# Per-column-half step orders for the up and down projections, with a fifth seven-product pair in the second half of down

A Trainium2 kernel in Tile, reviewed for correctness before it was run.

## The reference

~~~python
import math
import jax, jax.numpy as jnp
from jax import lax
import numpy as np
D_MODEL = 2048
BATCH = 1
SEQ = 256
DEPTH = 2
MIX_WIDTH = D_MODEL
GLA_HEADS = 8
GLA_DV = (MIX_WIDTH // 2) // GLA_HEADS
GLA_DK = GLA_DV // 2
GLA_GATE_RANK = 16
GLA_GATE_TAU = 16.0
GLA_CHUNK = 64
SB_HEADS = 8
SB_DH = (MIX_WIDTH // 2) // SB_HEADS
SB_BLOCK = 128
D_FF = 4 * D_MODEL
EPS = 1e-6
COL_SIZES = (
    GLA_HEADS * GLA_DK,
    GLA_HEADS * GLA_DK,
    GLA_HEADS * GLA_DV,
    GLA_HEADS * GLA_DV,
    GLA_GATE_RANK,
    SB_HEADS * SB_DH,
    SB_HEADS * SB_DH,
    SB_HEADS * SB_DH,
)
D_IN = sum(COL_SIZES)
COL_SPLITS = tuple(int(v) for v in np.cumsum(COL_SIZES)[:-1])
kernel_name = "hybrid_gla_stickbreaking_parallel_heads"
def rms_norm(x, g):
    xf = x.astype(jnp.float32)
    y = xf * lax.rsqrt(jnp.mean(xf * xf, axis=-1, keepdims=True) + EPS)
    return (y * g.astype(jnp.float32)).astype(x.dtype)
def split_heads(t, n_heads):
    b, s, _ = t.shape
    return t.reshape(b, s, n_heads, -1).transpose(0, 2, 1, 3)
def gla_chunked(q, k, v, log_a):
    b_, h_, t_, dk = q.shape
    dv = v.shape[-1]
    n = t_ // GLA_CHUNK
    f32 = jnp.float32
    q = q.astype(f32).reshape(b_, h_, n, GLA_CHUNK, dk) * (dk ** -0.5)
    k = k.astype(f32).reshape(b_, h_, n, GLA_CHUNK, dk)
    v = v.astype(f32).reshape(b_, h_, n, GLA_CHUNK, dv)
    g = log_a.astype(f32).reshape(b_, h_, n, GLA_CHUNK, dk)
    bcum = jnp.cumsum(g, axis=3)
    b_last = bcum[:, :, :, -1:, :]
    q_e = q * jnp.exp(bcum)
    k_e = k * jnp.exp(-bcum)
    causal = jnp.tril(jnp.ones((GLA_CHUNK, GLA_CHUNK), dtype=bool))
    scores = jnp.einsum('bhncd,bhnsd->bhncs', q_e, k_e)
    scores = jnp.where(causal, scores, 0.0)
    o_intra = jnp.einsum('bhncs,bhnse->bhnce', scores, v)
    k_dec = k * jnp.exp(b_last - bcum)
    u = jnp.einsum('bhncd,bhnce->bhnde', k_dec, v)
    decay = jnp.exp(b_last[:, :, :, 0, :])
    def step(state, inp):
        d, uu = inp
        return d[..., None] * state + uu, state
    s0 = jnp.zeros((b_, h_, dk, dv), f32)
    _, s_prev = lax.scan(step, s0, (jnp.moveaxis(decay, 2, 0), jnp.moveaxis(u, 2, 0)))
    s_prev = jnp.moveaxis(s_prev, 0, 2)
    o_inter = jnp.einsum('bhncd,bhnde->bhnce', q_e, s_prev)
    return (o_intra + o_inter).reshape(b_, h_, t_, dv)
def stick_breaking_attention(q, k, v):
    b_, h_, t_, d = q.shape
    n_blocks = t_ // SB_BLOCK
    qf = q.astype(jnp.float32)
    kf = k.astype(jnp.float32)
    vf = v.astype(jnp.float32)
    scale = 1.0 / math.sqrt(d)
    key_pos = jnp.arange(t_)
    def one_block(i):
        start = i * SB_BLOCK
        qb = lax.dynamic_slice_in_dim(qf, start, SB_BLOCK, axis=2)
        z = jnp.einsum('bhqd,bhkd->bhqk', qb, kf) * scale
        q_pos = start + jnp.arange(SB_BLOCK)
        mask = key_pos[None, :] < q_pos[:, None]
        log_beta = jax.nn.log_sigmoid(z)
        log_1m = jnp.where(mask, jax.nn.log_sigmoid(-z), 0.0)
        suffix = lax.cumsum(log_1m, axis=3, reverse=True) - log_1m
        a = jnp.where(mask, jnp.exp(log_beta + suffix), 0.0)
        return jnp.einsum('bhqk,bhkd->bhqd', a, vf)
    out = lax.map(one_block, jnp.arange(n_blocks))
    return jnp.moveaxis(out, 0, 2).reshape(b_, h_, t_, d)
def hybrid_layer(x, attn_norm, w_in, w_gate_up, b_gate, gla_out_norm,
                 sb_q_norm, sb_k_norm, sb_out_norm, w_o, mlp_norm, w_up, w_down):
    b_, s_, _ = x.shape
    h = rms_norm(x, attn_norm)
    proj = jnp.einsum('bsd,de->bse', h, w_in)
    g_q, g_k, g_v, g_gate, g_lr, s_q, s_k, s_v = jnp.split(proj, COL_SPLITS, axis=-1)
    gate_logits = jnp.einsum('bsr,re->bse', g_lr, w_gate_up) + b_gate
    log_a = jax.nn.log_sigmoid(gate_logits.astype(jnp.float32)) / GLA_GATE_TAU
    o_gla = gla_chunked(split_heads(g_q, GLA_HEADS), split_heads(g_k, GLA_HEADS),
                        split_heads(g_v, GLA_HEADS), split_heads(log_a, GLA_HEADS))
    o_gla = rms_norm(o_gla.transpose(0, 2, 1, 3), gla_out_norm).astype(x.dtype)
    o_gla = o_gla * jax.nn.silu(g_gate.reshape(b_, s_, GLA_HEADS, GLA_DV))
    o_gla = o_gla.reshape(b_, s_, GLA_HEADS * GLA_DV)
    sq = rms_norm(split_heads(s_q, SB_HEADS), sb_q_norm)
    sk = rms_norm(split_heads(s_k, SB_HEADS), sb_k_norm)
    o_sb = stick_breaking_attention(sq, sk, split_heads(s_v, SB_HEADS))
    o_sb = rms_norm(o_sb.transpose(0, 2, 1, 3), sb_out_norm).astype(x.dtype)
    o_sb = o_sb.reshape(b_, s_, SB_HEADS * SB_DH)
    mixed = jnp.concatenate([o_gla, o_sb], axis=-1)
    x = x + jnp.einsum('bse,ed->bsd', mixed, w_o)
    hm = rms_norm(x, mlp_norm)
    up = jnp.square(jax.nn.relu(jnp.einsum('bsd,df->bsf', hm, w_up)))
    return x + jnp.einsum('bsf,fd->bsd', up, w_down)
def setup_inputs(seed: int = 0) -> dict:
    key = jax.random.key(seed)
    ks = jax.random.split(key, 16)
    f32 = jnp.float32
    nrm = lambda k, shape, s: jax.random.normal(k, shape, f32) * s
    gain = lambda k, shape: 1.0 + 0.02 * jax.random.normal(k, shape, f32)
    return {
        "x": jax.random.normal(ks[0], (BATCH, SEQ, D_MODEL), f32),
        "attn_norm": gain(ks[1], (DEPTH, D_MODEL)),
        "w_in": nrm(ks[2], (DEPTH, D_MODEL, D_IN), D_MODEL ** -0.5),
        "w_gate_up": nrm(ks[3], (DEPTH, GLA_GATE_RANK, GLA_HEADS * GLA_DK), GLA_GATE_RANK ** -0.5),
        "b_gate": nrm(ks[4], (DEPTH, GLA_HEADS * GLA_DK), 0.1),
        "gla_out_norm": gain(ks[5], (DEPTH, GLA_DV)),
        "sb_q_norm": gain(ks[6], (DEPTH, SB_DH)),
        "sb_k_norm": gain(ks[7], (DEPTH, SB_DH)),
        "sb_out_norm": gain(ks[8], (DEPTH, SB_DH)),
        "w_o": nrm(ks[9], (DEPTH, MIX_WIDTH, D_MODEL), MIX_WIDTH ** -0.5),
        "mlp_norm": gain(ks[10], (DEPTH, D_MODEL)),
        "w_up": nrm(ks[11], (DEPTH, D_MODEL, D_FF), D_MODEL ** -0.5),
        "w_down": nrm(ks[12], (DEPTH, D_FF, D_MODEL), D_FF ** -0.5),
    }
def reference(x, attn_norm, w_in, w_gate_up, b_gate, gla_out_norm, sb_q_norm,
              sb_k_norm, sb_out_norm, w_o, mlp_norm, w_up, w_down):
    for l in range(DEPTH):
        x = hybrid_layer(x, attn_norm[l], w_in[l], w_gate_up[l], b_gate[l], gla_out_norm[l],
                         sb_q_norm[l], sb_k_norm[l], sb_out_norm[l], w_o[l],
                         mlp_norm[l], w_up[l], w_down[l])
    return x
_drawn_inputs = setup_inputs
def setup_inputs(seed=0):
    import zlib
    import numpy as np
    out = dict(_drawn_inputs(seed))
    spreads = {}
    factors = {'b_gate': 2.973,
     'gla_out_norm': 6.064,
     'sb_q_norm': 7.746,
     'sb_k_norm': 8.0,
     'sb_out_norm': 3.82}
    for name, (base, spread) in spreads.items():
        noise = np.random.default_rng([zlib.crc32(name.encode()), seed]).standard_normal(out[name].shape)
        drawn = base * np.exp(spread * noise) if base else spread * noise
        out[name] = __import__('jax').numpy.asarray(drawn.astype(out[name].dtype))
    for name, factor in factors.items():
        out[name] = (out[name] * factor).astype(out[name].dtype)
    return out
~~~

## The kernel before

This version passed the check below.

Parts that the change does not touch are left out, as marked.

~~~python
import heapq
import math
from contextlib import ExitStack, nullcontext
import concourse.bass as bass
import concourse.tile as tile
from concourse import mybir
from concourse._compat import with_exitstack
from concourse.masks import make_identity
F32 = mybir.dt.float32
F32R = mybir.dt.float32r
BF16 = mybir.dt.bfloat16
AF = mybir.ActivationFunctionType
ALU = mybir.AluOpType
AX = mybir.AxisListType
P = 128
EPS = 1e-6
WARM0, WARM1, WARM2, WARM3 = 10, 2, 3, 1
T2 = 5
NORMS = 4
EARLY = 0.0
ROWS = ("iv", "qk", "ik", "sq")
BIG = ("up", "down") + ROWS
UNITS = {
    "up": ([0, 1, 0, 1, 3, 1, 1, 3, 2, 2, 3, 3, 4, 4, 5, 5, 5, 5, 6, 6, 6, 6, 7, 7], (1, 3, 5, 6), (2, 7)),
    "down": ([0, 1, 0, 1, 3, 1, 1, 3, 2, 2, 3, 3, 4, 4, 5, 5, 5, 5, 6, 6, 6, 6, 7, 7], (1, 3, 5, 6), (2, 7)),
    "iv": ([0, 0, 1, 3, 1, 2, 2, 1, 1, 3, 4, 4, 5, 5, 5, 6, 5, 6, 6, 6, 7, 7], (1, 5, 6), (2, 7)),
    "qk": ([0, 1, 1, 1, 0, 3, 1, 3, 3, 2, 4, 2, 3, 4, 5, 4, 4, 5, 5, 5, 6, 6, 6, 6, 7, 7], (1, 3, 4, 5, 6), (2, 7)),
    "ik": ([0, 1, 1, 1, 0, 3, 1, 3, 3, 2, 4, 2, 3, 4, 5, 4, 4, 5, 5, 5, 6, 6, 6, 6, 7, 7], (1, 3, 4, 5, 6), (2, 7)),
    "sq": ([0, 1, 1, 1, 0, 3, 1, 3, 3, 2, 4, 2, 3, 4, 5, 4, 4, 5, 5, 5, 6, 6, 6, 6, 7, 7], (1, 3, 4, 5, 6), (2, 7)),
    (-1, "sq"): ([0, 1, 0, 1, 3, 1, 1, 3, 2, 2, 3, 3, 4, 4, 5, 5, 5, 5, 6, 6, 6, 6, 7, 7], (1, 3, 5, 6), (2, 7)),
    ("o", 0): ([4, 4, 5, 6, 0, 6, 0, 5, 1, 1, 7, 1, 0, 1, 0, 3, 2, 7, 2, 3], (0, 1), (5, 7)),
    ("o", 1): ([4, 0, 4, 0, 1, 0, 1, 1, 0, 5, 1, 5, 6, 2, 6, 2, 2, 3, 3, 3, 2, 3, 7, 7], (0, 1, 2, 3), (5, 7)),
    (1, "o", 0): ([4, 6, 4, 0, 6, 0, 0, 5, 1, 5, 1, 0, 1, 2, 1, 2, 7, 7, 3, 3], (0, 1), (5, 7)),
    (1, "o", 1): ([4, 0, 4, 0, 1, 1, 0, 0, 1, 5, 1, 6, 2, 5, 6, 2, 3, 2, 3, 3, 2, 3, 7, 7], (0, 1, 2, 3), (5, 7)),
}
SEEDED = {("o", 1): (2, 4, 3, 8), "down": (2, 4, 3, 8), (1, "down", 3, 1): ()}
FASTU = UNITS["up"][1]
FASTD = UNITS["down"][1]
FASTR = UNITS["qk"][1]
FASTO0 = UNITS["o", 0][1]
FASTO = UNITS["o", 1][1]
KEPT = tuple(i for i in FASTO if i not in FASTO0)
NEAR = {(l, c): 3.5 for l in range(2) for c in (1024, 1280, 1536, 1792, 2048, 2560)}
SOON = (("k", 0),)
ACTS = 17
MM, TR, V2, V1, A2, A1 = 0.227, 0.108, 1.15, 0.61, 1.0, 0.55
LAND, ADD = 7.0, 6.0
RING, LOWS, ADDS, RAWS = 5, 4, 2, 5
NX = {"sxh": len(FASTU), "sx": max(len(FASTD), len(FASTO))}
DEPTH = 2
D = 2048
T = 256
NT = T // P
KT = D // P
DFF = 4 * D
H = 8
DK = 64
DV = 128
CHUNK = 64
RANK = 16
GATE_TAU = 16.0
NEG = -1e30
C_GQ, C_GK, C_GV, C_GG = 0, 512, 1024, 2048
C_LR = 3072
C_SQ, C_SK, C_SV = 3088, 4112, 5136
class Plan:
    GAP = 0.06
    SAME = {"DVE": 0.115, "ACT": 0.06}
    CALM = 0.5
# ... lines 70 to 88 left out
    def flat(deps):
        out = []
        for d in deps:
            out.extend(Plan.flat(d) if isinstance(d, (list, tuple)) else [d])
        return [d for d in out if d]
    def add(self, engine, length, fn, *deps, lag=0.0):
        self.pieces.append(Plan.Piece(engine, length, fn, Plan.flat(deps), lag))
        return self.pieces[-1]
    def aside(self, length, fn, *deps):
        p = self.add("PE", length, fn, *deps)
        p.apart = True
        return p
    def take(self, kind, piece):
        hold = Plan.Hold(kind)
        piece.takes.append(hold)
# ... lines 104 to 108 left out
    def run(self, stock):
# ... lines 110 to 135 left out
        }
        free = dict.fromkeys(("PE", "SP", "POOL", "DVE", "ACT", "NONE"), 0.0)
        left = {p: len(p.deps) for p in self.pieces}
        at = dict.fromkeys(self.pieces, 0.0)
        ready = {"DVE": [], "ACT": [], "NONE": [], "APART": []}
        pool = {k: list(v) for k, v in stock.items()}
        order, events, count = [], [], 0
        for p in self.pieces:
            if not p.deps:
# ... lines 145 to 162 left out
        while events:
# ... lines 164 to 174 left out
            for e in free:
# ... lines 176 to 184 left out
                for h in p.takes:
                    h.m = pool[h.kind].pop(0)
                order.append(p)
                free[e] = now + p.length
                heapq.heappush(events, (free[e], count, None))
# ... lines 190 to 198 left out
                for u in p.users:
# ... lines 200 to 204 left out
                    if not left[u]:
                        heapq.heappush(events, (at[u], count, u))
                        count += 1
        assert len(order) == len(self.pieces)
        for p in order:
            if p.fn:
                p.fn()
# ... lines 212 to 230 left out
):
    nc = tc.nc
    PSUM = bass.MemoryType.PSUM
# ... lines 234 to 237 left out
    cpool = ctx.enter_context(tc.tile_pool(name="const", bufs=1, side="right"))
    xpool = ctx.enter_context(tc.tile_pool(name="resid", bufs=1, side="right"))
    apool = ctx.enter_context(tc.tile_pool(name="acts", bufs=ACTS))
    ppool = ctx.enter_context(tc.tile_pool(name="parts", bufs=4))
    wpool = ctx.enter_context(tc.tile_pool(name="weights", bufs=3, side="right"))
    tpool = ctx.enter_context(tc.tile_pool(name="temps", bufs=2, side="right"))
    spool = ctx.enter_context(tc.tile_pool(name="stats", bufs=6, side="right"))
    pools = {}
    scopes = {}
    def open_scope(space, **want):
# ... lines 248 to 250 left out
        for key, bufs in want.items():
            pools[key] = es.enter_context(
                tc.tile_pool(
# ... lines 254 to 258 left out
    def act_tile(dt, shape=(P, 4, T)):
        return apool.tile(list(shape), dt, tag="act", name=nm("act"))
    def new_bank(m):
        return pools["m"].tile([P, 512], F32, tag=f"m{m}", name=nm(f"m{m}_"))
# ... lines 263 to 266 left out
    ATT = ("wg", "ident16", "mask16", "tri", "nones", "gmask", "reset", "v4", "lr", "lrT", "ha", "hh", "hl", "hA", "on", "dec", "S", "kdz", "kd", "eg")
    MLP = ("whi5", "dlo", "sxh", "sx", "ts", "raw2")
    MANUAL = {mybir.EngineType.PE, mybir.EngineType.DVE, mybir.EngineType.Activation}
    def tmp(tag, shape, dt=F32, bufs=2):
        pool = pools["att"] if tag in ATT else pools["mlp"] if tag in MLP else tpool
        return pool.tile(list(shape), dt, tag=tag, name=nm(tag), bufs=bufs)
    open_scope("psum", m=1)
    turn_of = [0]
    def t2_tile(hold=None, shape=(P, 512)):
# ... lines 276 to 279 left out
        return tpool.tile(list(shape), F32, tag=f"t2_{m}", name=nm("t"), bufs=1)
    def stat(n):
        return spool.tile([P, n], F32, tag=f"st{n}", name=nm("st"))
    def f32(ap):
        return ap.bitcast(F32)
    ident = cpool.tile([P, P], F32, name="ident")
# ... lines 286 to 288 left out
    def new_kdz():
        kdz["t"] = tmp("kdz", [P, 3, 512], bufs=1)
        nc.gpsimd.memset(kdz["t"], 0.0)
    def build_constants(holds):
# ... lines 293 to 295 left out
        ):
            kc[key] = tmp(key, shape, dt, bufs=1)
        ident16, mask16, tri, nones, gmask, reset = (
            kc[k] for k in ("ident16", "mask16", "tri", "nones", "gmask", "reset")
# ... lines 300 to 327 left out
        new_kdz()
        kc["lrT"] = tmp("lrT", [RANK + 1, T], bufs=1)
        nc.gpsimd.memset(kc["lrT"], 1.0)
    NA = KT * DEPTH
    NB = NA + 4 * DEPTH
    graw = {}
    gcol = [cpool.tile([P, NA], F32, name="gcol_a"), cpool.tile([P, NB], F32, name="gcol_b")]
# ... lines 335 to 353 left out
    def load_gate_up(l):
        kc["wg"] = tmp("wg", [RANK + 1, 512], bufs=1)
        nc.sync.dma_start(kc["wg"][0:RANK], w_gate_up[l])
        nc.sync.dma_start(kc["wg"][RANK : RANK + 1], b_gate[l : l + 1, :])
    gqk = cpool.tile([P, DEPTH], F32, name="gqk")
    def load_small(hold):
        load_gains(1, (
            ("sq", sb_q_norm, 1), ("sk", sb_k_norm, 1), ("mlp", mlp_norm, KT),
            ("gla", gla_out_norm, 1), ("so", sb_out_norm, 1),
        ), hold)
    def finish_small():
        turn_gains(1)
        rq, rk = cols["sq"][1], cols["sk"][1]
        nc.vector.scalar_tensor_tensor(
            gqk, gcol[1][:, rq : rq + DEPTH], 1.0 / math.sqrt(DV),
            gcol[1][:, rk : rk + DEPTH], ALU.mult, ALU.mult,
        )
    xb = [xpool.tile([P, NT, 512], F32, name=f"xb{n}") for n in range(4)]
# ... lines 372 to 397 left out
        def root():
            nc.scalar.activation(y, ss, AF.Ln)
            nc.scalar.activation(y, y, AF.Exp, scale=-0.5)
        def step():
            nc.vector.tensor_tensor(t, y, y, ALU.mult)
            nc.vector.scalar_tensor_tensor(t, t, -0.5, ss, ALU.mult, ALU.mult)
            nc.vector.scalar_tensor_tensor(y, t, 1.5, y, ALU.add, ALU.mult)
        return y, (mean, root, step)
    class Operand:
        def __init__(self, key):
            self.key = key
            self.t = {}
            self.x = {}
            self.fourth = {}
            self.holds = {}
        def pair(self, i):
            self.t[i] = act_tile(F32R, (P, 2, 2, T))
            return self.t[i]
        def parts(self, k):
            t = self.t[k // 2]
            return t[:, k % 2, 0, :], t[:, k % 2, 1, :]
        def both(self, k):
            return self.t[k // 2][:, k % 2].rearrange("p a t -> p (a t)")
    def keeps(op, i):
        return op.key == "hT" or op.key == "mixed" and i in KEPT
    def fourth_at(op, i):
        return (KEPT if op.key == "mixed" else FASTR).index(i)
    def sums_of(op):
        return {"mixed": FASTO, "hT": FASTR, "hm": FASTU, "up": FASTD}[op.key]
    def forms(op, i, t, tag, hold):
        keep = keeps(op, i)
        e = []
        todo = []
        def sums():
            a11, a21, a12, a22 = (t[:, k, r * P : (r + 1) * P] for k in range(2) for r in range(2))
            n = 4 if keep else 3
            e.append(t2_tile(hold)[:, : n * P].rearrange("p (k c) -> p k c", c=P))
            s = e[0][:, 3, :] if keep else a21
            nc.vector.tensor_tensor(s, a21, a22, ALU.subtract)
            nc.vector.tensor_tensor(e[0][:, 0, :], a11, s, ALU.subtract)
            nc.vector.tensor_tensor(
                e[0][:, 1:3, :], t.rearrange("p k (r c) -> p k r c", c=P)[:, 1],
                e[0][:, :1, :].to_broadcast([P, 2, P]), ALU.subtract,
            )
        def high():
            if e:
                f = fourth_at(op, i) if keep else 0
                op.x[i] = tmp("sx" if f >= NX["sxh"] else tag, [P, 3, 2, P], F32R, bufs=NX["sx" if f >= NX["sxh"] else tag])
                todo.append((op.x[i], e[0][:, :3]))
                if keep:
                    if f > 3:
                        op.fourth[i] = tmp("sx", [P, 3, 2, P], F32R, bufs=NX["sx"])[:, :1]
                    else:
                        if "t" not in op.fourth:
                            op.fourth["t"] = act_tile(F32R, (P, 4, 2, P))
                        op.fourth[i] = op.fourth["t"][:, f : f + 1]
                    todo.append((op.fourth[i], e[0][:, 3:]))
            if i not in op.t:
                todo.append((op.pair(i), t))
            for d, src in todo:
                nc.scalar.activation(d[:, :, 0, :], src, AF.Copy)
        def low():
            for d, src in todo:
# ... lines 461 to 494 left out
    def norm_operand(op, n, key, l, between=None):
        both = [operand_parts(op, n, h2, key, l, ps_tile) for h2 in range(2)]
        got = None
        for h2, (turn, high, low, scaled) in enumerate(both):
# ... lines 499 to 502 left out
            if between and h2 == 0:
                got = between()
            if i in FASTR:
                k = FASTR.index(i)
                if k % 2 == 0:
                    turned0["t"] = act_tile(F32, (P, 2, 2, T))
                turned0[i] = turned0["t"][:, k % 2]
                after(1, lambda scaled=scaled, i=i: scaled(turned0[i]))
# ... lines 511 to 517 left out
    def new_ssq():
        return spool.tile([P, NT, 4], F32, tag="ssq", name=nm("ssq"), bufs=2)
# ... lines 520 to 523 left out
    def weight_loads(w2d, r0, c0, kt, width, fine=False, halves=1):
        raw = wpool.tile([P, kt, 2048 // kt], F32, tag="raw", name=nm("raw"))
        src = w2d[r0 : r0 + kt * P, c0 : c0 + width].rearrange("(k p) n -> p k n", p=P)
        step = 1 if fine else kt // halves
        def issue(s):
            nc.sync.dma_start(raw[:, s : s + step, :width], src[:, s : s + step, :])
        return raw, [lambda s=s: issue(s) for s in range(0, kt, step)]
    def weight_parts(w2d, r0, c0, kt, width, fine=False, halves=1, order=lambda k: None,
                     begun=None):
        full = 2048 // kt
        raw, loads = begun or weight_loads(w2d, r0, c0, kt, width, fine, halves)
        for issue in loads:
            issue()
        for s in range(2):
            hk = kt // 2
            hi = ppool.tile([P, hk, full], F32R, tag="whi", name=nm("whi"), bufs=4)
            lo = ppool.tile([P, hk, full], F32R, tag="wlo", name=nm("wlo"), bufs=4)
            step = 1 if fine else hk
            for q in range(0, hk, step):
                r = raw[:, s * hk + q : s * hk + q + step, :width]
                h = hi[:, q : q + step, :width]
                dep = order(s * hk + q)
                with tc.issue_after(dep) if dep else nullcontext():
                    newest["hi"] = nc.scalar.activation(h, r, AF.Copy).ins
# ... lines 548 to 551 left out
            yield hi, lo
    def first_unit(op, w2d, c0, width, hooks, order, ahead):
        acc = [new_bank(m) for m in (5, 7)]
        for i in range(4):
            def prep(i):
                return list(weight_parts(
                    w2d, 4 * i * P, c0, 4, width, halves=2, order=lambda k: order(i, k),
                ))
            parts = ahead
# ... lines 561 to 579 left out
    his = []
    hT = Operand("hT")
    ssq_first = new_ssq()
    load_gains(0, (("attn", attn_norm, KT),), queue=nc.scalar)
# ... lines 584 to 591 left out
    begun = weight_parts(
        w_in[0], 0, C_GV, 4, 512, fine=True, order=lambda k: his[max(1, k)],
        begun=(raw0, loads0),
    )
    def begin():
        got = next(begun)
        wait_on_x(WARM2)
        return got
    parts0 = [norm_operand(hT, 0, "attn", 0, begin)]
    parts0.append(next(begun))
    wait_on_x(WARM3)
    hooks = {}
    def next_x(n):
        load_x(n)
        with tc.issue_after(st["mm"]):
            norm_operand(hT, n, "attn", 0)
    for n, when in ((1, (0, 0)), (2, (0, 1)), (3, (1, 1))):
        hooks[when] = lambda n=n: next_x(n)
    for n in range(4):
        after((3, 5, 6, 7)[n], lambda n=n: norm_squares(n, ssq_first))
    u0 = first_unit(
        hT, w_in[0], C_GV, 512, hooks,
        lambda i, k: his[4 * i + 3], parts0,
    )
    gv0 = act_tile(F32, (P, NT, 512))
    assert not held
    open_scope("sbuf", mlp=1)
    DEEP = {"w": 3, "r": RAWS - 3, "p": 4, "q": RING - 4, "l": LOWS, "d": ADDS}
    plan = Plan()
    add, aside, take, release = plan.add, plan.aside, plan.take, plan.release
    free = {m: [] for m in range(1, 9)}
    banks = {}
    done, x_done, natural, last = {}, {}, {}, {}
    slots = {k: [] for k in DEEP}
    count = {"load": 0, "high": 0}
    opened = {"att": [], "mlp": []}
    using = {"att": [], "mlp": []}
    def kept():
        return Plan.Hold("act")
    def slot(kind):
        got = slots[kind]
# ... lines 633 to 642 left out
    def full_tile():
        return lazy(lambda: act_tile(F32, (P, NT, 512)))
    def combine(dst, a, b, op=ALU.add):
        nc.vector.tensor_tensor(dst, a, b, op)
    def vector(dst, a, b, *deps, op=ALU.add):
        return add("DVE", V1, lambda: combine(dst(), a(), b(), op), *deps)
    def squares(n, ss):
        p = add("ACT", 2 * A1, lambda: norm_squares(n, ss(), hold), x_done[n])
        hold = take("t2", p)
        release(hold, p)
        return p
    def norm_end(ss, *deps):
# ... lines 655 to 663 left out
        return box
    class Unit:
        def __init__(self, l, kind, q=0, n2=0):
            self.l, self.kind, self.q, self.n2 = l, kind, q, n2
        def at(self, *key):
            return (self.kind, self.q, self.n2) == key
    def unit_order(u):
        for key in ((u.l, u.kind, u.q, u.n2), (u.l, u.kind, u.n2), (u.l, u.kind), (u.kind, u.n2), u.kind):
            if key in UNITS:
                return UNITS[key]
    def seeded(u):
        if u.kind not in ("o", "down"):
            return ()
        for key in ((u.l, u.kind, u.q, u.n2), (u.kind, u.q, u.n2), (u.kind, u.n2), u.kind):
            if key in SEEDED:
                return SEEDED[key]
        return ()
    def added(u, j):
        return j in unit_order(u)[2]
    def by_columns(u, j):
        return added(u, j) and j in (unit_order(u)[0][0], unit_order(u)[0][-1])
    def step_banks(u, j, is_fast):
        if added(u, j) and not by_columns(u, j):
            return ((2, 4, 3, 8),) * 2
        return ((2, 3), (5, 7), (1, 6), (4,)) if is_fast else ((2, 4), (3, 8))
    def weights(u, i):
        if u.kind == "o":
            src = w_o[u.l][2 * i * P : (2 * i + 2) * P, u.n2 * 1024 : (u.n2 + 1) * 1024]
        elif u.kind == "up":
            c0 = u.q * 2048 + u.n2 * 1024
            src = w_up[u.l][2 * i * P : (2 * i + 2) * P, c0 : c0 + 1024]
        elif u.kind in ROWS:
            c0 = {"iv": C_SV, "ik": C_SK, "qk": C_GQ, "sq": C_SQ}[u.kind]
            src = w_in[u.l + 1][2 * i * P : (2 * i + 2) * P, c0 : c0 + 1024]
        else:
            r0 = u.q * 2048 + 2 * i * P
            src = w_down[u.l][r0 : r0 + 2 * P, u.n2 * 1024 : (u.n2 + 1) * 1024]
        return src.rearrange("(k p) n -> p k n", p=P)
    def raw_tile(kind):
        if kind == "r":
            return tmp("raw2", [P, 2, 1024], bufs=2)
        return wpool.tile([P, 2, 1024], F32, tag="raw", name=nm("raw"))
    def load(u, i):
        box = []
        kind = "r" if count["load"] % RAWS >= 3 else "w"
        count["load"] += 1
        def fn():
            box.append(raw_tile(kind))
# ... lines 712 to 724 left out
    def parts(src, readers, deps, n=2, by_dma=False, view=None, cols=None):
# ... lines 726 to 736 left out
        def high():
            box["h"] = (
                tmp("whi5", [P, 2, 512], F32R, bufs=1) if kind == "q"
                else ppool.tile([P, 2, 512], F32R, tag="whi", name=nm("whi"), bufs=4)
            )
            nc.scalar.activation(view(box["h"]), src(), AF.Copy)
        def low():
            box["l"] = ppool.tile([P, 2, 512], F32R, tag="wlo", name=nm("wlo"), bufs=LOWS)
            nc.vector.tensor_tensor(view(box["l"]), src(), f32(view(box["h"])), ALU.subtract)
        def negated():
            box["l"] = tmp("dlo", [P, 2, 512], F32R, bufs=ADDS)
            nc.scalar.activation(box["l"], src(), AF.Copy, scale=-1.0)
        def add_weights():
# ... lines 750 to 767 left out
    def steps(u, op, j, is_fast, r, ld, readers):
# ... lines 769 to 796 left out
        def first():
            box["13"] = tmp("ts", [P, 2, 512], bufs=1)
            ends = r().rearrange("p k (c n) -> p (k c) n", c=2)[:, ::3, :]
            combine(box["13"], ends, w(0, 1)().unsqueeze(1).to_broadcast([P, 2, 512]))
# ... lines 801 to 816 left out
        ]
    def block_of(n2, m):
        c, tt = divmod((2, 4, 3, 8).index(m), NT)
        return xb[2 * n2 + c][:, tt, :]
    def seed(n2, m):
        def fn():
            banks[m] = new_bank(m)
            nc.scalar.activation(banks[m], block_of(n2, m), AF.Copy)
        return add("ACT", A1, fn, free[m], x_done.get(2 * n2 + (m in (3, 8)), []))
    def product(m, blocks, box, begin, end, on_seed):
        if begin and not on_seed:
# ... lines 828 to 837 left out
        return lambda: banks[m]
    def made(op, i, get, tag, first, *source):
        box, holds = [], []
        is_fast = i in sums_of(op)
        def part(k):
            if not box:
                box.extend(forms(op, i, get(), tag, holds[0] if holds else None))
            box[k]()
        e = add("DVE", 1.05, lambda: part(0), first) if is_fast else first
        b = add(
            "ACT", A1 * (2 if is_fast else 1), lambda: part(1), e,
            opened["mlp"] if is_fast and tag else [],
        )
        if is_fast and keeps(op, i) and "fourth" not in op.holds:
            op.holds["fourth"] = take("act", b)
        if ("t", i) not in op.holds:
            op.holds["t", i] = take("act", b)
        low = add("DVE", 1.1 if is_fast else V1, lambda: part(2), b)
        if is_fast:
            holds.append(take("t2", e))
        for hold in (*holds, *source):
            release(hold, low)
        return e, low
    def turned(n, h2, m, op, key, l, tag):
        turn, high, low, scaled = operand_parts(op, n, h2, key, l, lambda: new_bank(m))
        i = 2 * n + h2
        a = add("PE", 4 * TR, turn, x_done[n], free[m])
        if i in sums_of(op):
            box = []
            b = add("ACT", A1, lambda: box.append(scaled(hold=hold)), a)
            hold = take("t2", b)
            free[m] = [b]
            return made(op, i, lambda: box[0], tag, b, hold)[1]
        b = add("ACT", A1, high, a)
        op.holds["t", i] = take("act", b)
        c = add("DVE", 1.0, low, b)
        free[m] = [b, c]
        return c
    def down_tail(u):
        end = u.kind == "down" and u.q == 3 and u.l + 1 == DEPTH
        n2 = u.n2
        x11, x21, x12, x22 = (
            (lambda ap=xb[2 * n2 + c][:, tt, :]: ap) for c in range(2) for tt in range(2)
        )
        box = {}
# ... lines 883 to 887 left out
        def sums(p, seeds):
            if len(seeds) == 4:
# ... lines 890 to 893 left out
                w = add("DVE", V1, new_dw, c, p[6])
                box["hold"] = take("t2", w)
                a = vector(x12, bk(5), dw, w, p[5], seeds[3])
                b = vector(x21, bk(7), dw, w, p[7], seeds[4])
# ... lines 898 to 903 left out
            c = add("ACT", A1, copy, p[1])
            box["hold"] = take("t2", c)
            if 2 in seeds:
                s11 = add("ACT", A1, lambda: nc.scalar.activation(x11(), banks[1], AF.Copy), p[1], seeds[2])
# ... lines 908 to 910 left out
            if 3 not in seeds and 8 not in seeds:
                right = xb[2 * n2 + 1]
                s12 = s22 = add("DVE", V2, lambda: combine(
                    right, right, banks[5].unsqueeze(1).to_broadcast([P, NT, 512])
# ... lines 915 to 931 left out
        def store(c, tt):
            if end:
                n = 2 * n2 + c
                nc.sync.dma_start(ov[:, tt, n * 512 : (n + 1) * 512], xb[n][:, tt, :])
        def half(c, p):
            got = []
            for tt, (m, dst) in enumerate((((2, x11), (4, x21)), ((3, x12), (8, x22)))[c]):
                turn = m == 4 and "minus" in box
                before = [box["s"][2 * c + tt]] + [box["s"][3]] * turn if "minus" in box else (
                    box["s"][2 * c + tt] if end and n2 else []
                )
                def fn(m=m, dst=dst, tt=tt, turn=turn):
                    combine(dst(), banks[m], dst(), ALU.subtract if turn else ALU.add)
                    if n2:
                        store(c, tt)
                free[m] = [add("DVE", V1, fn, p[m], before)]
                got += [*free[m], box["s"][2 * c + tt]]
                if end and not n2:
                    add("NONE", 0.0, lambda tt=tt: store(c, tt), *got[-2:])
            x_done[2 * n2 + c] = got
        return sums, half, None
    def up_tail(u):
        box = {}
        into = u.kind not in ROWS
        norm = R[u.l]["up"] if into else R[u.l + 1]["in"]
        holds = {}
        def y(h, tt):
            return lambda: box[h][:, tt, :]
        def copy():
            box[0], box[1] = act_tile(F32, (P, NT, 512)), act_tile(F32, (P, NT, 512))
            nc.scalar.activation(box[0][:, 0, :], banks[1], AF.Copy)
        def new_dw():
            box["w"] = t2_tile(box["hold"])
            combine(box["w"], banks[6], box[0][:, 0, :], ALU.subtract)
        def sums(p, seeds):
            c = add("ACT", A1, copy, p[1])
            holds.update((h, take("act", c)) for h in range(2))
            w = add("DVE", V1, new_dw, c, p[6])
            box["hold"] = take("t2", w)
            a = vector(y(1, 0), bk(5), lambda: box["w"], w, p[5])
            b = vector(y(0, 1), bk(7), lambda: box["w"], w, p[7])
# ... lines 973 to 978 left out
            for tt, m in enumerate(((2, 4), (3, 8))[h]):
                minus = ALU.subtract if (h, tt) == (0, 1) else ALU.add
                before = [box["s"][2 * h + tt]] + [box["s"][3]] * ((h, tt) == (0, 1))
                a = vector(y(h, tt), bk(m), y(h, tt), p[m], before, op=minus)
                free[m] = [a]
                def relu(tt=tt):
                    nc.scalar.activation(
                        box[h][:, tt, :], box[h][:, tt, :],
                        AF.Relu if into else AF.Copy, scale=norm["rr"][:, tt : tt + 1],
                    )
                box["r", h].append(add("ACT", A1, relu, a, norm["done"]))
            if not into:
                natural[u.kind, h] = (lambda: box[h]), box["r", h], holds[h]
        def turn(h):
            op = up.setdefault((u.l, u.q), Operand("up"))
            for i, m in enumerate(((5, 7), (1, 6))[h]):
                def turn_one(i=i, m=m):
                    pt = box["p", h, i] = new_bank(m)
                    for j in range(2):
                        for tt in range(NT):
                            c = (2 * i + j) * P
                            nc.tensor.transpose(
                                pt[:, j * T + tt * P : j * T + (tt + 1) * P],
                                box[h][:, tt, c : c + P], ident,
                            )
                def square(i=i):
                    box["t", h, i] = t2_tile(box["hold", h, i], (P, 2, T))
                    nc.scalar.activation(
                        box["t", h, i].rearrange("p j t -> p (j t)"),
                        box["p", h, i], AF.Square,
                    )
                a = add("PE", 4 * TR, turn_one, box["r", h], free[m])
                release(holds[h], a)
                sq = add("ACT", A1, square, a, box.get("sq"))
                box["hold", h, i] = take("t2", sq)
                box["sq"] = sq
                free[m] = [sq]
                pair = 4 * u.n2 + 2 * h + i
                done["down", u.q, pair] = made(
                    op, pair, lambda i=i: box["t", h, i], "sx", sq, box["hold", h, i]
                )[1]
        return sums, half, turn
    def big_unit(u, was, tail, after_tail):
        order, quick, _ = unit_order(u)
        op = {"o": mixed, "up": hm, "down": up.get((u.l, u.q)), **dict.fromkeys(ROWS, hN)}[u.kind]
        final = u.kind in ("down", "o") and u.n2 == 1 or u.at("up", 3, 1)
        of_pair, uses = {j: 0 for j in order}, []
        for j in order:
            uses.append(step_banks(u, j, j in quick)[of_pair[j]])
            of_pair[j] += 1
        last_use = {m: k for k, ms in enumerate(uses) for m in ms}
        begun, p, running, seeds = set(), {}, {}, {}
        raw = {j: load(u, j) for j in (range(8) if u.kind in BIG else dict.fromkeys(order))}
        for k, j in enumerate(order):
            if j not in running:
                running[j] = steps(u, op, j, j in quick, *raw[j])
            (box, h, lo, users), prods = next(running[j])
            ready = done.get((u.kind if u.kind not in ROWS else "in", u.q, j))
            for m, blocks in prods:
                begin, end = m not in begun, last_use[m] == k
                begun.add(m)
                on_seed = m in seeded(u)
                if begin and on_seed:
                    seeds[m] = seed(u.n2, m)
                p[m] = add(
                    "PE", 3 * MM * len(blocks),
                    lambda a=(m, blocks, box, begin, end, on_seed): product(*a),
                    h, lo, ready, (seeds[m] if on_seed else free[m]) if begin else [],
                )
                for tile_users in users:
                    tile_users.append(p[m])
                if final and ("t", j) in op.holds:
                    release(op.holds["t", j], p[m])
                last_row = u.kind == ROWS[-1] or u.at("o", 0, 1)
                if last_row and j in quick and m == 5 and keeps(op, j):
                    release(op.holds["fourth"], p[m])
            if k < 2 and was and was.kind == "up":
                after_tail[2](k)
            if k < 2 and was and was.kind == "o":
                n = 2 * was.n2 + k
                for h2 in range(2):
                    done["up", 0, 2 * n + h2] = turned(
                        n, h2, ((5, 7), (1, 6))[k][h2], hm, "mlp", u.l, "sxh"
                    )
            if 0 <= u.l < DEPTH - 1 and k < 2 and (u.at("down", 3, 1) or u.kind == ROWS[0]):
                n = k + 2 * (u.kind == ROWS[0])
                for h2 in range(2):
                    done["in", 0, 2 * n + h2] = turned(
                        n, h2, ((5, 7), (1, 6))[k][h2], hN, "attn", u.l + 1, "sxh"
                    )
            if k == max(last_use[m] for m in (5, 7, 1, 6)):
# ... lines 1070 to 1073 left out
    def narrow(l, c0, w, ms):
# ... lines 1075 to 1109 left out
        p = {}
        for g, (raw, ld, readers) in enumerate(lds):
            for s in range(2):
                box, h, lo, users = parts(
                    lambda s=s, raw=raw: raw[0][:, hk * s : hk * (s + 1), :w],
                    readers, ld, view=view, cols=hk * w,
                )
# ... lines 1117 to 1139 left out
    def into_bank(length, fn, *deps):
# ... lines 1141 to 1144 left out
        p = between(length, run, *deps)
        box["hold"] = take("bank", p)
        return p, (lambda: box["ps"]), box["hold"]
    def into(m):
# ... lines 1149 to 1160 left out
    def norm_tile(key, hold, n):
        tile_ = spool.tile([P, 8], F32, tag=f"{key}{hold.m}", name=nm("st"), bufs=1)
# ... lines 1163 to 1179 left out
    def heads_norm(core, rows, w, *deps):
# ... lines 1181 to 1184 left out
        for i, (row, dep) in enumerate(rows):
            hold = Plan.Hold("t2")
            sq = lazy(lambda hold=hold: t2_tile(hold))
            def square(row=row, sq=sq):
                nc.scalar.activation(sq()[:, :w], row(), AF.Square)
            def total(i=i, sq=sq):
                nc.vector.tensor_reduce(
                    ss()[:, i * nh : (i + 1) * nh],
                    sq()[:, :w].rearrange("p (h d) -> p h d", d=P), AX.X, ALU.add,
                )
            a = core("ACT", 0.2 + w * 8.3e-4, square, dep, *deps)
# ... lines 1196 to 1228 left out
    def scores(qT, kT, h, *deps):
# ... lines 1230 to 1249 left out
        W = 3 * T
        first = between(1.5, begin, *deps, was_used.get("outs", [])[-2:-1])
        z["holds"] = [take("bank", first), take("bank", first)]
        def za():
            return z["a"]
        def zb():
            return z["b"][:, :T]
        def absolute():
            a = z["ha"] = tmp("ha", [P, W], bufs=1)
            nc.scalar.activation(a[:, : 2 * T], za(), AF.Abs)
            nc.scalar.activation(a[:, 2 * T :], zb(), AF.Abs)
# ... lines 1261 to 1268 left out
        def high():
            z["hh"] = tmp("hh", [P, W], F32R, bufs=1)
            nc.scalar.activation(z["hh"], z["ha"], AF.Copy)
        def low():
            z["hl"] = tmp("hl", [P, W], F32R, bufs=1)
            nc.vector.tensor_tensor(z["hl"], z["ha"], f32(z["hh"]), ALU.subtract)
        def sums():
# ... lines 1276 to 1285 left out
        def weigh():
            A = z["hA"] = tmp("hA", [P, W], bufs=1)
# ... lines 1288 to 1326 left out
    def to_operand(op, i, o, gcol, turn_in, *deps, sums=False):
# ... lines 1328 to 1346 left out
        if sums:
            b = add("ACT", 0.68, scaled, a)
            box["hold"] = take("t2", b)
            done_with(hold, b)
            done["o", 0, i] = made(op, i, lambda: box["t"], "sx", b, box["hold"])[1]
            return a
        b = add("ACT", 0.68, high, a)
        op.holds["t", i] = take("act", b)
        c = done["o", 0, i] = add("DVE", 0.75, low, b)
        done_with(hold, b, c)
        using["att"].extend((b, c))
        return a
    def attend(l):
# ... lines 1360 to 1373 left out
        o = add("NONE", 0.0, begin, using["mlp"])
        small_hold = take("t2", o) if l == 0 else None
        using["att"] = []
        opened["att"] = [o]
        landed = add("NONE", 0.0, None, add("NONE", 0.0, None, o, lag=6.0))
        consts = core("DVE", 0.9, lambda: build_constants(spare), lag=9.0)
        spare = [take("t2", consts) for _ in range(2)]
        for hold in spare:
            release(hold, consts)
# ... lines 1383 to 1388 left out
        if l == 0:
# ... lines 1390 to 1393 left out
            def gains():
                nc.vector.tensor_copy(gcol[1], pg()[:, :NB])
                rq, rk = cols["sq"][1], cols["sk"][1]
                nc.vector.scalar_tensor_tensor(
                    gqk, gcol[1][:, rq : rq + DEPTH], 1.0 / math.sqrt(DV),
# ... lines 1399 to 1603 left out
        def gla_pair(e, v, vc, *deps):
# ... lines 1605 to 1630 left out
            def carry():
                S = box["S"] = tmp("S", [P, 3, P], bufs=2)
# ... lines 1633 to 1802 left out
    R = {l: {} for l in range(DEPTH)}
# ... lines 1804 to 1854 left out
_INS = [
# ... lines 1856 to 1858 left out
_OUTS = [((1, 256, 2048), "float32")]
def build(shapes):
# ... lines 1861 to 1865 left out
    for name in _INS:
        shape, dtype = shapes[name]
        args.append(
            nc.dram_tensor(
# ... lines 1870 to 1872 left out
    for i, (shape, dtype) in enumerate(_OUTS):
        dt = _mybir.dt.from_np(_np.dtype(dtype))
        args.append(nc.dram_tensor(f"out_{i}_dram", shape, dt, kind="ExternalOutput").ap())
# ... lines 1876 to 1886 left out
~~~

## The change

The change splits the step orders of `up` and `down` by column half, so each half can be tuned alone. In the second half of `down`, weight pair 7 moves from eight plain block products to the seven-product scheme, and pair 4 takes over its DMA-added low part. The operand combinations for pair 7 go into one extra `act` tile, tracked by `op.late` and a `("late", i)` hold. A new load order, `LOADS`, brings pair 7's weights in earlier, with the aim of shortening tensor-engine time.

~~~diff
--- before.py
+++ after.py
@@ -20,23 +20,27 @@
 EARLY = 0.0
 ROWS = ("iv", "qk", "ik", "sq")
 BIG = ("up", "down") + ROWS
 UNITS = {
-    "up": ([0, 1, 0, 1, 3, 1, 1, 3, 2, 2, 3, 3, 4, 4, 5, 5, 5, 5, 6, 6, 6, 6, 7, 7], (1, 3, 5, 6), (2, 7)),
-    "down": ([0, 1, 0, 1, 3, 1, 1, 3, 2, 2, 3, 3, 4, 4, 5, 5, 5, 5, 6, 6, 6, 6, 7, 7], (1, 3, 5, 6), (2, 7)),
-    "iv": ([0, 0, 1, 3, 1, 2, 2, 1, 1, 3, 4, 4, 5, 5, 5, 6, 5, 6, 6, 6, 7, 7], (1, 5, 6), (2, 7)),
-    "qk": ([0, 1, 1, 1, 0, 3, 1, 3, 3, 2, 4, 2, 3, 4, 5, 4, 4, 5, 5, 5, 6, 6, 6, 6, 7, 7], (1, 3, 4, 5, 6), (2, 7)),
-    "ik": ([0, 1, 1, 1, 0, 3, 1, 3, 3, 2, 4, 2, 3, 4, 5, 4, 4, 5, 5, 5, 6, 6, 6, 6, 7, 7], (1, 3, 4, 5, 6), (2, 7)),
-    "sq": ([0, 1, 1, 1, 0, 3, 1, 3, 3, 2, 4, 2, 3, 4, 5, 4, 4, 5, 5, 5, 6, 6, 6, 6, 7, 7], (1, 3, 4, 5, 6), (2, 7)),
-    (-1, "sq"): ([0, 1, 0, 1, 3, 1, 1, 3, 2, 2, 3, 3, 4, 4, 5, 5, 5, 5, 6, 6, 6, 6, 7, 7], (1, 3, 5, 6), (2, 7)),
-    ("o", 0): ([4, 4, 5, 6, 0, 6, 0, 5, 1, 1, 7, 1, 0, 1, 0, 3, 2, 7, 2, 3], (0, 1), (5, 7)),
-    ("o", 1): ([4, 0, 4, 0, 1, 0, 1, 1, 0, 5, 1, 5, 6, 2, 6, 2, 2, 3, 3, 3, 2, 3, 7, 7], (0, 1, 2, 3), (5, 7)),
-    (1, "o", 0): ([4, 6, 4, 0, 6, 0, 0, 5, 1, 5, 1, 0, 1, 2, 1, 2, 7, 7, 3, 3], (0, 1), (5, 7)),
-    (1, "o", 1): ([4, 0, 4, 0, 1, 1, 0, 0, 1, 5, 1, 6, 2, 5, 6, 2, 3, 2, 3, 3, 2, 3, 7, 7], (0, 1, 2, 3), (5, 7)),
+    ('up', 0): ([0, 1, 0, 1, 3, 1, 3, 2, 1, 2, 3, 3, 4, 4, 5, 5, 5, 5, 6, 6, 6, 6, 7, 7], (1, 3, 5, 6), (2, 7)),
+    ('up', 1): ([0, 1, 0, 1, 3, 1, 1, 3, 2, 2, 3, 3, 4, 4, 5, 5, 5, 5, 6, 6, 6, 6, 7, 7], (1, 3, 5, 6), (2, 7)),
+    ('down', 0): ([0, 1, 0, 1, 3, 1, 1, 3, 2, 3, 2, 3, 4, 4, 5, 5, 5, 5, 6, 6, 6, 6, 7, 7], (1, 3, 5, 6), (2, 7)),
+    ('down', 1): ([1, 0, 0, 1, 3, 1, 1, 3, 2, 7, 2, 3, 7, 5, 3, 5, 5, 7, 5, 7, 6, 6, 6, 4, 6, 4], (1, 3, 5, 6, 7), (2, 4)),
+    (0, 'down', 3, 1): ([0, 1, 0, 1, 3, 1, 1, 3, 2, 2, 3, 3, 4, 4, 5, 5, 5, 5, 6, 6, 6, 6, 7, 7], (1, 3, 5, 6), (2, 7)),
+    'iv': ([0, 0, 1, 3, 1, 2, 2, 1, 1, 3, 4, 4, 5, 5, 5, 6, 5, 6, 6, 6, 7, 7], (1, 5, 6), (2, 7)),
+    'qk': ([0, 1, 1, 1, 0, 3, 1, 3, 3, 2, 4, 2, 3, 4, 5, 4, 4, 5, 5, 5, 6, 6, 6, 6, 7, 7], (1, 3, 4, 5, 6), (2, 7)),
+    'ik': ([0, 1, 1, 1, 0, 3, 1, 3, 3, 2, 4, 2, 3, 4, 5, 4, 4, 5, 5, 5, 6, 6, 6, 6, 7, 7], (1, 3, 4, 5, 6), (2, 7)),
+    'sq': ([0, 1, 1, 1, 0, 3, 1, 3, 3, 2, 4, 2, 3, 4, 5, 4, 4, 5, 5, 5, 6, 6, 6, 6, 7, 7], (1, 3, 4, 5, 6), (2, 7)),
+    (-1, 'sq'): ([0, 1, 0, 1, 3, 1, 1, 3, 2, 2, 3, 3, 4, 4, 5, 5, 5, 5, 6, 6, 6, 6, 7, 7], (1, 3, 5, 6), (2, 7)),
+    ('o', 0): ([4, 4, 5, 6, 0, 6, 0, 5, 1, 1, 7, 1, 0, 1, 0, 3, 2, 7, 2, 3], (0, 1), (5, 7)),
+    ('o', 1): ([4, 0, 4, 0, 1, 0, 1, 1, 0, 5, 1, 5, 6, 2, 6, 2, 2, 3, 3, 3, 2, 3, 7, 7], (0, 1, 2, 3), (5, 7)),
+    (1, 'o', 0): ([4, 6, 4, 0, 6, 0, 0, 5, 1, 5, 1, 0, 1, 2, 1, 2, 7, 7, 3, 3], (0, 1), (5, 7)),
+    (1, 'o', 1): ([4, 0, 4, 0, 1, 1, 0, 0, 1, 5, 1, 6, 2, 5, 6, 2, 3, 2, 3, 3, 2, 3, 7, 7], (0, 1, 2, 3), (5, 7)),
 }
 SEEDED = {("o", 1): (2, 4, 3, 8), "down": (2, 4, 3, 8), (1, "down", 3, 1): ()}
-FASTU = UNITS["up"][1]
-FASTD = UNITS["down"][1]
+LOADS = (0, 1, 2, 3, 7, 5, 6, 4)
+FASTU = UNITS["up", 0][1]
+FASTD = UNITS["down", 0][1]
 FASTR = UNITS["qk"][1]
 FASTO0 = UNITS["o", 0][1]
 FASTO = UNITS["o", 1][1]
 KEPT = tuple(i for i in FASTO if i not in FASTO0)
@@ -409,8 +413,9 @@
             self.t = {}
             self.x = {}
             self.fourth = {}
             self.holds = {}
+            self.late = ()
         def pair(self, i):
             self.t[i] = act_tile(F32R, (P, 2, 2, T))
             return self.t[i]
         def parts(self, k):
@@ -422,9 +427,9 @@
         return op.key == "hT" or op.key == "mixed" and i in KEPT
     def fourth_at(op, i):
         return (KEPT if op.key == "mixed" else FASTR).index(i)
     def sums_of(op):
-        return {"mixed": FASTO, "hT": FASTR, "hm": FASTU, "up": FASTD}[op.key]
+        return {"mixed": FASTO, "hT": FASTR, "hm": FASTU, "up": FASTD}[op.key] + op.late
     def forms(op, i, t, tag, hold):
         keep = keeps(op, i)
         e = []
         todo = []
@@ -441,9 +446,9 @@
             )
         def high():
             if e:
                 f = fourth_at(op, i) if keep else 0
-                op.x[i] = tmp("sx" if f >= NX["sxh"] else tag, [P, 3, 2, P], F32R, bufs=NX["sx" if f >= NX["sxh"] else tag])
+                op.x[i] = act_tile(F32R, (P, 4, 2, P))[:, :3] if i in op.late else tmp("sx" if f >= NX["sxh"] else tag, [P, 3, 2, P], F32R, bufs=NX["sx" if f >= NX["sxh"] else tag])
                 todo.append((op.x[i], e[0][:, :3]))
                 if keep:
                     if f > 3:
                         op.fourth[i] = tmp("sx", [P, 3, 2, P], F32R, bufs=NX["sx"])[:, :1]
@@ -677,8 +682,10 @@
         for key in ((u.l, u.kind, u.q, u.n2), (u.kind, u.q, u.n2), (u.kind, u.n2), u.kind):
             if key in SEEDED:
                 return SEEDED[key]
         return ()
+    def late(u):
+        return u.kind == "down" and tuple(i for i in unit_order(u)[1] if i not in FASTD)
     def added(u, j):
         return j in unit_order(u)[2]
     def by_columns(u, j):
         return added(u, j) and j in (unit_order(u)[0][0], unit_order(u)[0][-1])
@@ -849,8 +856,10 @@
             opened["mlp"] if is_fast and tag else [],
         )
         if is_fast and keeps(op, i) and "fourth" not in op.holds:
             op.holds["fourth"] = take("act", b)
+        if i in op.late:
+            op.holds["late", i] = take("act", b)
         if ("t", i) not in op.holds:
             op.holds["t", i] = take("act", b)
         low = add("DVE", 1.1 if is_fast else V1, lambda: part(2), b)
         if is_fast:
@@ -990,8 +999,9 @@
             if not into:
                 natural[u.kind, h] = (lambda: box[h]), box["r", h], holds[h]
         def turn(h):
             op = up.setdefault((u.l, u.q), Operand("up"))
+            op.late = late(Unit(u.l, "down", u.q, 1))
             for i, m in enumerate(((5, 7), (1, 6))[h]):
                 def turn_one(i=i, m=m):
                     pt = box["p", h, i] = new_bank(m)
                     for j in range(2):
@@ -1027,9 +1037,9 @@
             uses.append(step_banks(u, j, j in quick)[of_pair[j]])
             of_pair[j] += 1
         last_use = {m: k for k, ms in enumerate(uses) for m in ms}
         begun, p, running, seeds = set(), {}, {}, {}
-        raw = {j: load(u, j) for j in (range(8) if u.kind in BIG else dict.fromkeys(order))}
+        raw = {j: load(u, j) for j in (LOADS if late(u) else range(8) if u.kind in BIG else dict.fromkeys(order))}
         for k, j in enumerate(order):
             if j not in running:
                 running[j] = steps(u, op, j, j in quick, *raw[j])
             (box, h, lo, users), prods = next(running[j])
@@ -1048,8 +1058,10 @@
                 for tile_users in users:
                     tile_users.append(p[m])
                 if final and ("t", j) in op.holds:
                     release(op.holds["t", j], p[m])
+                if m == 6 and ("late", j) in op.holds and u.n2:
+                    release(op.holds["late", j], p[m])
                 last_row = u.kind == ROWS[-1] or u.at("o", 0, 1)
                 if last_row and j in quick and m == 5 and keeps(op, j):
                     release(op.holds["fourth"], p[m])
             if k < 2 and was and was.kind == "up":
~~~

## The check

The check is the build for the chip, then a run in the instruction-level simulator with its race detector on. The run must end, and the outputs must be finite and agree with the reference within bounds. The ways it can end:

A. it passes
B. a data race: two accesses to the same memory (SBUF, PSUM or DRAM) that nothing orders, a PSUM bank conflict among them
C. a semaphore race: a wait that different increments can meet, or an increment or clear that is not ordered with a wait and can change what the wait sees
D. deadlock or hang: instructions wait on each other for ever, whether the build finds the cycle, the simulator stops, or the run times out
E. NaN or inf turns up in an output or on the way
F. wrong values: finite, but they differ from the reference by more than the check allows
G. a read of memory that was never written or still holds another tile's data, or an access out of bounds
H. the build refuses the kernel: no space, an operand or instruction that the hardware rules do not allow, or a check of the builder such as low-precision accumulation
I. the chip stops the program with an error

## The review, before the run

**Tables and keys.** `unit_order` tries `(u.kind, u.n2)`, so `('up', 0)`, `('up', 1)`, `('down', 0)` and `('down', 1)` all resolve. `(0, 'down', 3, 1)` wins through the four-part key. In the new `('down', 1)` list, pairs 1, 3, 5, 6 and 7 occur four times and pairs 0, 2 and 4 twice: 26 entries, matching four fast steps and two plain ones. `FASTD` stays `(1, 3, 5, 6)`. `late(u)` is `(7,)` for every second half except layer 0, q=3, and the concatenation in `sums_of` is tuple with tuple. Safe.

**Banks.** The last uses of banks 5, 7, 1 and 6 fall at or before step 22. Banks 2 and 4 end at 23 and 24, banks 3 and 8 at 25. Pair 4 is last and added, so `by_columns` gives it `(2, 4), (3, 8)`. Starting with pair 1 opens banks 2 and 3 first; seeding is per bank, so that is harmless.

**Weight slots.** With `LOADS`, the sixth load reuses pair 0's slot (done at step 2), the seventh pair 1's (step 6), and the eighth pair 2's (step 10). At step 13 pairs 3, 7, 5, 6 and 4 fill the five slots. No cycle shows. The `ts` tile has one buffer while three fast pairs now interleave; its ordering is in omitted lines, but the plan asserts that every piece was ordered.

**The late tile.** `act_tile(F32R, (P, 4, 2, P))` is 4 KiB per partition, the same as the other `act` tiles, and the slice covers exactly the three forms written. The tails suggest that the forms feed banks 3, 7 and 6, and that bank 4 takes a22 from `op.t`. Release at `m == 6` in the second half then follows the last reader. The hold adds one tile per operand against 17, which leaves some risk of a stall in the plan.

**The operand itself deserves the least trust.** In `forms`, `s = e[0][:, 3, :] if keep else a21` is followed by `tensor_tensor(s, a21, a22, ALU.subtract)`. Without `keep`, the block a21 of `t` is overwritten in place by a21 − a22. Only afterwards does `high` run `todo.append((op.pair(i), t))`, so `op.t[i]` holds a11, a21 − a22, a12, a22. That suits a pair that is fast in every unit, because the fast scheme needs the difference and not a21.

A pair that is fast in one unit and plain in another needs `keep`, which puts the difference in `op.fourth` and leaves `t` whole. `KEPT` exists for exactly this: pairs in `FASTO` but not in `FASTO0`. Pair 7 of `down` is now such a pair, yet `keeps` is still `op.key == "hT" or op.key == "mixed" and i in KEPT`, which is false for `"up"`.

`sums_of(op)` now contains 7, so `made` builds pair 7 through `sums()`. Both halves share the operand `up.get((u.l, u.q))`. In `('down', 0)`, pair 7 is in the added set `(2, 7)` and not in the fast set, so the first half multiplies `op.t[7]` as a plain operand. For tokens 128 to 255 and output columns 0 to 1023 it computes (a21 − a22)·B1 + a22·B2 instead of a21·B1 + a22·B2.

The missing term is a22·B1 over 128 features. With squared-ReLU activations of second moment about 1.5 and weight variance 1/8192, its deviation is about sqrt(128·1.5/8192) ≈ 0.15 per quarter. It occurs in three quarters of layer 0 and four of layer 1, so about 0.3 per layer against a residual of order one. That is far beyond the rounding of a high/low split, and it is finite. Nothing in the diff restores a21 or gives the plain step another source.

**Ordering.** These accesses are on Tile tiles, so Tile orders them. The in-place write is a legal, ordered access, so no race or unwritten-read report would expose it.

A 4%, B 1%, C 1%, D 5%, E 1%, F 84%, G 1%, H 3%, I 0%

Forecast: F

## The result

The version gave wrong values.

~~~text
output 0 (1, 256, 2048): relative error 1.015e-01 (under 2e-2 is asked for); farthest at (0, 175, 547): -0.43692004680633545 for 6.674892902374268
~~~

## The repair

A later version passed the same check. Against the failing version:

~~~diff
--- before.py
+++ after.py
@@ -18,19 +18,19 @@
 T2 = 5
 NORMS = 4
 EARLY = 0.0
 ROWS = ("iv", "qk", "ik", "sq")
 BIG = ("up", "down") + ROWS
 UNITS = {
     ('up', 0): ([0, 1, 0, 1, 3, 1, 3, 2, 1, 2, 3, 3, 4, 4, 5, 5, 5, 5, 6, 6, 6, 6, 7, 7], (1, 3, 5, 6), (2, 7)),
     ('up', 1): ([0, 1, 0, 1, 3, 1, 1, 3, 2, 2, 3, 3, 4, 4, 5, 5, 5, 5, 6, 6, 6, 6, 7, 7], (1, 3, 5, 6), (2, 7)),
     ('down', 0): ([0, 1, 0, 1, 3, 1, 1, 3, 2, 3, 2, 3, 4, 4, 5, 5, 5, 5, 6, 6, 6, 6, 7, 7], (1, 3, 5, 6), (2, 7)),
-    ('down', 1): ([1, 0, 0, 1, 3, 1, 1, 3, 2, 7, 2, 3, 7, 5, 3, 5, 5, 7, 5, 7, 6, 6, 6, 4, 6, 4], (1, 3, 5, 6, 7), (2, 4)),
+    ('down', 1): ([0, 1, 0, 1, 3, 1, 1, 3, 2, 2, 3, 3, 4, 4, 5, 5, 5, 5, 6, 6, 6, 6, 7, 7], (1, 3, 5, 6), (2, 7)),
     (0, 'down', 3, 1): ([0, 1, 0, 1, 3, 1, 1, 3, 2, 2, 3, 3, 4, 4, 5, 5, 5, 5, 6, 6, 6, 6, 7, 7], (1, 3, 5, 6), (2, 7)),
     'iv': ([0, 0, 1, 3, 1, 2, 2, 1, 1, 3, 4, 4, 5, 5, 5, 6, 5, 6, 6, 6, 7, 7], (1, 5, 6), (2, 7)),
     'qk': ([0, 1, 1, 1, 0, 3, 1, 3, 3, 2, 4, 2, 3, 4, 5, 4, 4, 5, 5, 5, 6, 6, 6, 6, 7, 7], (1, 3, 4, 5, 6), (2, 7)),
     'ik': ([0, 1, 1, 1, 0, 3, 1, 3, 3, 2, 4, 2, 3, 4, 5, 4, 4, 5, 5, 5, 6, 6, 6, 6, 7, 7], (1, 3, 4, 5, 6), (2, 7)),
     'sq': ([0, 1, 1, 1, 0, 3, 1, 3, 3, 2, 4, 2, 3, 4, 5, 4, 4, 5, 5, 5, 6, 6, 6, 6, 7, 7], (1, 3, 4, 5, 6), (2, 7)),
     (-1, 'sq'): ([0, 1, 0, 1, 3, 1, 1, 3, 2, 2, 3, 3, 4, 4, 5, 5, 5, 5, 6, 6, 6, 6, 7, 7], (1, 3, 5, 6), (2, 7)),
     ('o', 0): ([4, 4, 5, 6, 0, 6, 0, 5, 1, 1, 7, 1, 0, 1, 0, 3, 2, 7, 2, 3], (0, 1), (5, 7)),
     ('o', 1): ([4, 0, 4, 0, 1, 0, 1, 1, 0, 5, 1, 5, 6, 2, 6, 2, 2, 3, 3, 3, 2, 3, 7, 7], (0, 1, 2, 3), (5, 7)),
     (1, 'o', 0): ([4, 6, 4, 0, 6, 0, 0, 5, 1, 5, 1, 0, 1, 2, 1, 2, 7, 7, 3, 3], (0, 1), (5, 7)),
~~~

## Why

**The fault.** The new `('down', 1)` entry puts pair 7 in the fast set `(1, 3, 5, 6, 7)`. `('down', 0)` keeps it out of its fast set and lists it in `(2, 7)`, as a plain pair with an added low part. Both halves use one operand, `up.get((u.l, u.q))`.

`op.late = late(Unit(u.l, "down", u.q, 1))` makes `op.late` equal to `(7,)`, and `sums_of` now returns `... + op.late`. So `made` treats pair 7 as fast and calls `sums()`. `keeps(op, i)` is false for key `"up"`, so `s = e[0][:, 3, :] if keep else a21` selects a21 itself. `nc.vector.tensor_tensor(s, a21, a22, ALU.subtract)` then overwrites that block of `t`.

After that, `high()` runs `todo.append((op.pair(i), t))` and copies the altered `t` into `op.t[7]`. The operand holds a11, a21 − a22, a12, a22. A high and low split of that block only represents the wrong number accurately.

Here `k` numbers the feature block and `r` the token block, so a21 is feature block 0 for tokens 128 to 255. The first half of `down`, columns 0 to 1023, needs a21·B1 + a22·B2 and gets (a21 − a22)·B1 + a22·B2. The error is −a22·B1 over 128 features.

**From there to the message.** The farthest element, (0, 175, 547), lies in that quadrant. One missing term has deviation about sqrt(128·1.5/8192) ≈ 0.15. It occurs in three quarters of layer 0, whose q=3 has its own entry, and in four of layer 1.

Spread over the output, seven such terms in one quadrant give about 0.20 rms. The raised output gains suggest an output rms near 5.6, so the direct share is about 0.036. That already exceeds 2e-2.

The rest of 0.1015, and the miss of 7.1 at one element, most likely come from layer 1 acting on a disturbed x. The large `sb_q_norm` and `sb_k_norm` factors make its attention sharp, which fits that. These figures are estimates, not run.

**The repair.** It changes one line, the `('down', 1)` entry, back to fast set `(1, 3, 5, 6)` and added set `(2, 7)`. `late(u)` is then empty or false everywhere, `op.late` is `()`, pair 7 never enters `sums()`, and `op.t[7]` stays whole.

This cures the version by withdrawing the feature. `LOADS`, `op.late` and the `("late", i)` hold remain without effect, and the in-place write still waits for the next list that is fast in one half only. The new `('up', 0)` and `('down', 0)` orders were kept, so they do not fail the check by themselves.

One way to keep the idea would be to store the difference apart from `t`. The late tile is `act_tile(F32R, (P, 4, 2, P))[:, :3]`, whose fourth slot is free, but `steps` would have to read it there. Not run.

**Not settled.** The repaired line also undoes the step order, the added pair 4 and the use of `LOADS`, so no run isolates the in-place write. Most of `steps` and of `product` is left out. The formula of the relative error is not shown.

## On a chip

The fault would do the same harm on a chip: the subtraction and the later copy are ordered and legal, so the hardware would compute the same wrong sums without an error. This rests on the code; no hardware run is shown.

## The review in hindsight

The review forecast F and named the cause. The deciding step was to read `s = e[0][:, 3, :] if keep else a21` together with the later `todo.append((op.pair(i), t))`, and then to ask which unit still reads `op.t[7]` as a plain operand. It also saw that `KEPT` already covered this situation for `mixed` and that `keeps` had not been extended to `"up"`. The region it predicted, tokens 128 to 255 and columns 0 to 1023, contains the reported element.

One flaw is real. It weighed the error against "a residual of order one". `gla_out_norm` is multiplied by 6.064 and `sb_out_norm` by 3.82, so the attention output of each layer adds a variance of roughly 14 and the output rms is nearer 5.6. The direct error is then about 0.036 against a limit of 2e-2, a much narrower margin than 0.3 against order one suggests. Its words "far beyond" were about the rounding of a high/low split, and there they hold. The `factors` table in the reference would have shown this. The review also left out how layer 1 could magnify a disturbed input, which the 7.1 miss points to.

## What to carry to other kernels

When an operand is shared by several units and a table decides which form each unit uses, list every reader of the stored form before moving an entry in one unit only. A preparation step that overwrites its source in place is safe only while every reader that comes after the overwrite wants the altered form. If the code already has a keep-the-original path for one operand, check that its condition covers the new one. For the size of an error, take the output's scale from the actual input factors.
